# A change to a kernel

A Trainium2 kernel in Tile for eight cores. Each change is traced through the code before it is run; then its result is given, and at the end why.

## The inputs

From the reference program:

~~~python
D_MODEL = 1024
BATCH = 1
SEQ = 512
DEPTH = 2
GRID_W = 64
CTX_LEN = 256
HEAD_DIM = 64
ATTN_W = D_MODEL // 2
N_Q_HEADS = ATTN_W // HEAD_DIM
N_KV_HEADS = max(1, N_Q_HEADS // 4)
GQA_GROUP = N_Q_HEADS // N_KV_HEADS
KV_W = N_KV_HEADS * HEAD_DIM
ROPE_AXIS_DIM = HEAD_DIM // 2
ROPE_THETA = 10000.0
Q_BLOCK = 128
FOURIER_W = D_MODEL // 4
FOURIER_GROUPS = 4
FOURIER_GROUP_DIM = FOURIER_W // FOURIER_GROUPS
HYENA_W = D_MODEL - ATTN_W - FOURIER_W
HYENA_BANDS = 16
HYENA_EMB = 1 + 2 * HYENA_BANDS
HYENA_FILTER_W = 64
HYENA_FAST_DECAY = 0.3
HYENA_SLOW_DECAY = 1.5
HYENA_TARGET = 1e-2
MIX_W = ATTN_W + FOURIER_W + HYENA_W
Q0 = 0
K0 = ATTN_W
V0 = K0 + KV_W
F0 = V0 + KV_W
H0 = F0 + FOURIER_W
IN_W = H0 + 3 * HYENA_W
D_FF = int(math.ceil(8 * D_MODEL / 3 / 128)) * 128
NORM_EPS = 1e-6
kernel_name = 'hybrid_attn_fourier_hyena_dit'
~~~

## The kernel

This version passes the check below. Parts that the changes do not touch are left out, as marked.

~~~python
import math
import ml_dtypes
import numpy as np
from concourse import bass, mybir
F32 = mybir.dt.float32
F16 = mybir.dt.float16
BF16 = mybir.dt.bfloat16
AF = mybir.ActivationFunctionType
OP = mybir.AluOpType
AX = mybir.AxisListType
GROUPS = [list(range(8))]
EPS = 1e-6
def input_shard_spec():
    return {}
def make_constants():
    L = 512
# ... lines 17 to 20 left out
    sc = np.stack([np.cos(odd), np.sin(odd)], axis=1)
    sc = sc.reshape(4, 128, 2, L).transpose(1, 0, 2, 3)
    ev = 2 * np.pi * (np.outer(n, n) % L) / L
    cs = np.stack([np.cos(ev), np.sin(ev)], axis=1)
    cs = cs.reshape(4, 128, 2, L).transpose(1, 0, 2, 3)
    c64 = 2 * np.pi * (np.outer(np.arange(64), np.arange(64)) % 64) / 64.0
    ch = np.concatenate([np.cos(c64), -np.sin(c64)], axis=0) / 8.0
    ch = np.stack([ch[:, 0:32], ch[:, 32:64]], axis=0)
# ... lines 29 to 53 left out
    rope = np.stack([cos, sin], axis=0).reshape(2, 6, 128, 64).transpose(2, 0, 1, 3)
    c = np.ascontiguousarray
    return dict(
        sc=c(sc).astype(np.float16),
        cs=c(cs).astype(np.float16),
        ch=c(ch).astype(np.float16),
        z=c(z),
        dec=dec,
        rope=c(rope).astype(np.float16),
# ... lines 63 to 65 left out
def kernel(tc, ins, outs):
# ... lines 67 to 71 left out
    V, S, P, T, D = nc.vector, nc.scalar, nc.gpsimd, nc.tensor, nc.sync
# ... lines 73 to 78 left out
    ):
        def mm(name, dtype=F32):
            return ps.tile([128, 512 if dtype == F32 else 1024], dtype, tag="mm", bufs=4, name=name)
        def big(name):
            return ps.tile([128, 1024], F32, tag="big", bufs=2, name=name)
        def warm(n):
            pw = mm("p_warm")
            for _ in range(n):
                T.matmul(pw[:], ones16[:], zeros[:], start=True, stop=True)
# ... lines 88 to 90 left out
        box = {}
        def after(token):
            hold[0] = token
# ... lines 94 to 101 left out
        loaded = [None]
        def load(out, in_, eng=None):
            inst = (eng or D).dma_start(out=out, in_=in_)
            if hold[0] is not None:
                tc.add_manual_dep(
                    inst.ins,
                    hold[0].ins.name,
                    mybir.DependencyInfo(mybir.DependencyClass.Sync, mybir.DependencyReason.DATA),
                    reason="loads leave the queues to the exchange",
                )
            loaded[0] = inst
# ... lines 113 to 119 left out
        def start_win(l, w, part=(0, 1)):
# ... lines 121 to 130 left out
        idb = cst.tile([128, 128], BF16, name="idb")
# ... lines 132 to 137 left out
        wma, wma_src = load_wmod(0, 0, 2048, "wf", 1)
        load(out=r0[0:1, :], in_=ins["c"][0:1, ds(pid * 128, 128)])
        load(out=r0[1:2, :], in_=ins["c_ctx"][ds(pid * 128, 128)].unsqueeze(0))
        load(out=idb[:], in_=const["ident"][:, :])
        load(out=xob[0:64, :], in_=ins["x"][0, ds(pid * 64, 64), :])
        load(out=xob[64:96, :], in_=ins["ctx"][0, ds(pid * 32, 32), :])
        load(out=wma, in_=wma_src)
        w_in = [load_win(0), None]
        start_win(0, w_in[0], (0,))
        load(out=rm[:], in_=ins["b_mod"][:, :].rearrange("l (s p) -> (l s) p", p=128))
        load(out=ra[:], in_=ins["g_pre_mix"][:, :].rearrange("l (j p) -> (l j) p", p=128))
# ... lines 149 to 156 left out
        sc = cst.tile([128, 4, 2, 512], F16, name="sc")
        rope = cst.tile([128, 2, 6, 64], F16, name="rope")
        gqk = cst.tile([128, 2, 2, 64], BF16, name="gqk")
        rh = cst.tile([8, 96], BF16, name="rh")
        fd = cst.tile([128, 4, 2, 512], F16, name="fd", tag="cs")
        ch = cst.tile([128, 32], F16, name="ch")
        rf = cst.tile([16, 352], BF16, name="rf")
        load(out=zt[:], in_=const["z"][:, :])
# ... lines 165 to 175 left out
        load(out=w3b[:, 0, :], in_=w3src[:, ds(pid * 32, 32)])
        load(out=w3b[:, 1, :], in_=w3src[:, ds(pid * 32 + 256, 32)])
        load(out=rope[:], in_=const["rope"][:, :, :, :])
        for q, name in enumerate(("g_q", "g_k")):
            load(out=gqk[:, :, q, :], in_=ins[name][:, :].partition_broadcast(128))
        load(out=rh[0:6, :].rearrange("a (g c) -> a g c", g=3), in_=ins["w_hy_conv"][:, :, :].rearrange("l t (g c) -> (l t) g c", g=3)[:, :, ds(pid * 32, 32)])
        load(out=rh[6:8, :].rearrange("a (g c) -> a g c", g=3), in_=ins["b_hy_conv"][:, :].rearrange("l (g c) -> l g c", g=3)[:, :, ds(pid * 32, 32)])
# ... lines 183 to 192 left out
        onesb = cst.tile([128, 1], BF16, name="onesb")
# ... lines 194 to 204 left out
        startup.__enter__()
        csl = cst.tile([128, 2], F16, name="csl")
# ... lines 207 to 226 stand in the diff
            with tc.collective(replica_groups=GROUPS, shared_outs=[ef], sems=1) as cc:
                (recv,) = cc.sems
# ... lines 229 to 238 stand in the diff
            return where
        def pre_gain(mod, l, s_sh, gain):
# ... lines 241 to 256 left out
        def col_sum(p1, col, sq, ntk, js=range(8), first=True, last=True):
# ... lines 258 to 266 left out
        def spread(r, ntk, name):
            dg = wrk.tile([96, 96], F32, name="dg", tag="dg")
            V.tensor_scalar_mul(dg[0:ntk, 0:ntk], ident[0:ntk, 0:ntk], r[0:ntk])
            p2 = mm(name)
# ... lines 271 to 277 stand in the diff
            with tc.collective(replica_groups=GROUPS, shared_outs=[d[:] for d, _ in both], sems=len(both)) as cc:
                incs = [
                    cc.remote_dma_broadcast_einops(
                        d[:].rearrange("p j (r t) -> p j r t", r=8), o[:], remote_sem=sem, repeat="R p j t -> S p j R t"
# ... lines 282 to 287 stand in the diff
        def gained(pre, ntk):
            g = pre[0]
            xg = act.tile([128, 8, 96], F32, name="xg", tag="xg", bufs=1)
            P.tensor_tensor(xg[:, :, 0:64], xc[:, :, 0:64], side(g, 0, 64), OP.mult)
            if ntk == 96:
# ... lines 293 to 299 stand in the diff
            m = act.tile([128, 8, 96], F32, name="mres", tag="mres")
            p1 = mm("p_st")
            with tc.manual_schedule(
                engines={mybir.EngineType.DVE, mybir.EngineType.Pool, mybir.EngineType.Activation, mybir.EngineType.PE}
            ):
# ... lines 305 to 349 left out
                ox = act.tile([128, 8, 64], F16, name="ox", tag="ox", bufs=1)
# ... lines 351 to 358 left out
                if ntk == 96:
                    oc = act.tile([128, 8, 32], F16, name="oc", tag="oc", bufs=1)
                    q = mg[:, :, 64:96]
                    V.tensor_tensor(q, m[:, :, 64:96], side(g, 1, 32), OP.mult)
                    V.tensor_tensor(q, q, over_j(rb1[:, 64:96]), OP.mult)
                    V.tensor_tensor(q, q, xg[:, :, 64:96], OP.add)
# ... lines 365 to 370 stand in the diff
        def filter_hidden():
            rcb = cst.tile([128, 4], F32, name="rcy")
            p = mm("p_rhy", BF16)
# ... lines 374 to 402 left out
            return (h1, h2), lambda _: hidden_stage(1)
        def filter_taps(h2):
# ... lines 405 to 411 stand in the diff
                        p3[:, 64 * t : 64 * t + 64],
                        h2[64 * l : 64 * l + 64, 128 * (t0 + t) : 128 * (t0 + t) + 128],
# ... lines 414 to 424 left out
                ab = wrk.tile([128, 4, 2, 32], F16, name="ab", tag="ab", bufs=3)
                S.activation(ab[:, 0:nt], hd[:, 0:nt], AF.Abs)
# ... lines 427 to 433 stand in the diff
            for case, (ab, nt) in enumerate(abs_):
                for t in range(2 * nt):
                    T.matmul(
                        pn[:, 32 * case : 32 * case + 32],
                        ones16[:],
                        ab[:, t // 2, t % 2, :],
                        start=t == 0,
                        stop=t == 2 * nt - 1,
# ... lines 442 to 453 stand in the diff
                        na = 3 if t < 2 else 2
                        T.matmul(
                            pf[:, 96 * j : 96 * j + 32 * na],
                            fd[:, t, q, 128 * j : 128 * j + 128],
                            pm[:, t, 0:na, q, :],
# ... lines 459 to 464 stand in the diff
            V.tensor_scalar_mul(kn[:].rearrange("p j a c -> p (j a c)"), ki[:].rearrange("p j a c -> p (j a c)"), -1.0)
            for case, l in enumerate((0, 1, 0)):
                V.scalar_tensor_tensor(
                    kr[:, :, case, :],
                    hyb[:, l, :].unsqueeze(1).to_broadcast([128, 4, 32]),
                    1.0 / 32.0,
                    kr[:, :, case, :],
# ... lines 472 to 481 stand in the diff
                gh = g.rearrange("p (a h d) -> p a h d", a=2, h=2)
                so = sg[:, :, q, :].rearrange("p t (a h d) -> p t a h d", a=2, h=2)
                si = rope[:, 1].rearrange("p t (a h d) -> p t a h d", a=2, h=2)
                for h in range(2):
                    behind(token, P.tensor_tensor(
                        so[:, :, :, h, :],
                        si[:, :, :, h, :],
                        gh[:, :, 1 - h, :].unsqueeze(1).to_broadcast([128, 6, 2, 16]),
                        OP.mult,
                    ))
            return cg, sg
# ... lines 493 to 496 left out
        every = act.tile([128, 8, 96], F32, name="everya", tag="gr", bufs=1)
# ... lines 498 to 501 left out
        xg = act.tile([128, 8, 96], F32, name="xg", tag="xg", bufs=1)
        def first_norm():
# ... lines 504 to 508 left out
            T.transpose(p[:, 0:96], rm[:], idb[0:96, 0:96])
            V.tensor_copy(rmc[:], p[:, 0:96])
            p = mm("p_ra", BF16)
# ... lines 512 to 518 stand in the diff
        oc = act.tile([128, 8, 32], F16, name="oc", tag="oc", bufs=1)
        for v, lo, hi, o in ((0, 0, 64, ox), (1, 64, 96, oc)):
# ... lines 521 to 530 stand in the diff
            wf = wts.tile([128, 2, 1024], BF16, tag="wf", bufs=1, name="wf")
            wff = wts.tile([128, 2, 256], BF16, tag="wff", bufs=1, name="wff")
            return wo, wf, wff
        def start_wf(l, w):
            wo, wf, wff = w
            load(out=wff[:], in_=ins["w_fourier"][l, :, :].rearrange("(t p) n -> p t n", p=128))
# ... lines 537 to 544 stand in the diff
            src = ins["w_up"][l, :, :].rearrange("(k p) n -> p k n", p=128)
            for gv in range(2):
                load(out=wu[:, :, gv, :], in_=src[:, :, ds(pid * 352 + gv * 2816, 352)])
# ... lines 548 to 553 left out
        after(box["token"])
        start_win(0, w_in[0], (1,))
# ... lines 556 to 569 stand in the diff
                in_=ins["w_ffn_conv"][:, :, ds(pid * 352 + gv * 2816, 352)].rearrange("l t c -> (l t) c"),
            )
            load(out=rf[12 + 2 * gv : 14 + 2 * gv, :], in_=ins["b_ffn_conv"][:, ds(pid * 352 + gv * 2816, 352)])
        cs = cst.tile([128, 4, 2, 512], F16, name="cs", tag="cs")
# ... lines 574 to 586 stand in the diff
            pt = mm("p_wft", BF16)
            for jt in range(2):
                for it in range(2):
                    T.transpose(
                        pt[:, 256 * jt + 128 * it : 256 * jt + 128 * it + 128],
                        wff[:, it, 128 * jt : 128 * jt + 128],
                        idb[:],
                    )
            S.copy(wft[:].rearrange("p a b -> p (a b)"), pt[:, 0:512])
            tmp = act.tile([128, 2, 1024], F16, tag="gr", bufs=1, name="wfo")
            return wft, tmp
        def fold_part(l, state, it):
            wo, wf, wff = w_out[l]
            wft, tmp = state
            for n in range(2):
                pf = mm("p_wfo")
                for jt in range(2):
                    T.matmul(
                        pf[:],
                        wft[:, jt, 128 * it : 128 * it + 128],
                        wf[:, jt, 512 * n : 512 * n + 512],
                        start=jt == 0,
                        stop=jt == 1,
                    )
                S.copy(tmp[:, it, 512 * n : 512 * n + 512], pf[:])
            for q in range(4):
                D.dma_start(out=wo[64:96, 4 * it + q, :], in_=tmp[32 * q : 32 * q + 32, it, :])
        def fold_fourier(l):
            state = fold_start(l)
            fold_part(l, state, 0)
            fold_part(l, state, 1)
        def conv3(pt, n, w0, w1, w2, b, dst):
            S.activation(dst, pt, AF.Identity, bias=b, scale=w1)
            V.scalar_tensor_tensor(dst[:, 1:n], pt[:, 0 : n - 1], w0, dst[:, 1:n], OP.mult, OP.add)
            V.scalar_tensor_tensor(dst[:, 0 : n - 1], pt[:, 1:n], w2, dst[:, 0 : n - 1], OP.mult, OP.add)
        def alltoall(dst, src):
            with tc.collective(replica_groups=GROUPS, shared_outs=[dst], sems=1) as cc:
                (recv,) = cc.sems
# ... lines 625 to 633 stand in the diff
            mix = act.tile([128, 8, ntk], F16, name="mix", tag="mix", bufs=1)
            def tok(t, j):
# ... lines 636 to 644 stand in the diff
                c0, c1 = (0, 256) if full else (64, 192)
                pa = mm("p_a")
                for u in range(2):
                    for j in range(8):
                        T.matmul(
# ... lines 650 to 695 stand in the diff
                if q == 1:
                    V.tensor_copy(qkt[:, q, 0 : 128 * n], pt[0:64, 0 : 128 * n])
# ... lines 698 to 704 stand in the diff
                qt = qkt[:, 0, 128 * t : 128 * t + 128]
                if t < 4:
                    T.matmul(pss[:, 0:512], qt, qkt[:, 1, 0:512], start=True, stop=True)
# ... lines 708 to 713 left out
                pr = wrk.tile([128, 768], F16, name="pr", tag="pr")
# ... lines 715 to 728 stand in the diff
                live[t] = ptt, sm
            def weigh(t):
                ptt, sm = live.pop(t)
                chunks = range(6) if t < 4 else range(4, 6)
                V.reciprocal(sm[:], sm[:])
                po = mm("p_o")
                for n, c in enumerate(chunks):
                    T.matmul(
                        po[:, 0:64], ptt[:, 128 * n : 128 * n + 128], vf[:, c, 0:64], start=n == 0, stop=n == len(chunks) - 1
                    )
                V.tensor_scalar_mul(o16[:, t, :], po[:, 0:64], sm[:])
            def attn_out(w):
                t0, ntl = ((0, 4), (4, 2))[w]
                lo, hi = ((0, 64), (64, 96))[w]
                pt = mm("p_ot", F16)
# ... lines 744 to 757 stand in the diff
                        col = 128 * j + 64 * q
                        for t in range(4):
                            w = 2 if (t < 2 and l == 0) else 1
                            T.matmul(
                                pd[:, col : col + 32 * w],
                                sc[:, t, q, 128 * j : 128 * j + 128],
                                ut[:, t, 0:w, :].rearrange("p w c -> p (w c)"),
                                start=t == 0,
                                stop=t == 3,
# ... lines 767 to 773 stand in the diff
                pdv = pd[:].rearrange("p (j q w c) -> p j q w c", j=4, q=2, w=2)
                for w in range(nw):
                    case = (l, 2)[w]
# ... lines 777 to 782 left out
                    V.tensor_tensor(t2[:, :, 0, w, :], pdv[:, :, 1, w, :], ki[:, :, case, :], OP.mult)
                    V.tensor_tensor(t2[:, :, 1, w, :], pdv[:, :, 0, w, :], kn[:, :, case, :], OP.mult)
# ... lines 785 to 869 stand in the diff
            for j in range(8):
# ... lines 871 to 877 left out
        def ffn(l, hx, hc, fill):
# ... lines 879 to 881 left out
            rec = act.tile([128, 3, 8, ntk], F16, name="gr", tag="gr", bufs=1)
# ... lines 883 to 931 left out
                        )
# ... lines 933 to 942 stand in the diff
        def fill_mod():
            p = mm("p_rb_", BF16)
            T.transpose(p[:, 0:48], rb[:], idb[0:48, 0:48])
# ... lines 946 to 953 stand in the diff
                pre_gain(mod, 0, 3, rcb[:, 16:24]),
                post_gain(mod, 0, 5, rcb[:, 32:40]),
            ]
            box["xg"] = gained(box[0][2], 96)
        def fill_conv():
            p = mm("p_rf", BF16)
            rcf = cst.tile([128, 3, 16], F32, name="rcf")
            for i in range(3):
                m = 128 if i < 2 else 96
                T.transpose(p[0:m, 16 * i : 16 * i + 16], rf[:, 128 * i : 128 * i + m], idb[0:16, 0:16])
# ... lines 964 to 981 stand in the diff
        wo1 = wts.tile([128, 8, 1024], BF16, tag="wo", bufs=1, name="wmod1")
        wmb = wo1[:].rearrange("p a b -> p (a b)")[:, 0:6144]
# ... lines 984 to 994 stand in the diff
                pre_gain(mod, 1, 3, rcb[:, 24:32]),
                post_gain(mod, 1, 5, rcb[:, 40:48]),
            ]
            box["xg"] = gained(box[1][0], 96)
        pb = ffn(0, hx, hc, fill_mod1)
        after(box["token"])
        w_in[1] = load_win(1)
        w_out[1] = load_wout(1)
# ... lines 1003 to 1023 stand in the diff
        py = mm("p_out", BF16)
        yall = wts.tile([64, 2, 8, 512], BF16, tag="wo", bufs=1, name="yall")
# ... lines 1026 to 1029 left out
        parts = [yall[:, a] for a in range(2)]
        with tc.collective(replica_groups=GROUPS, shared_outs=parts, sems=2) as cc:
            incs = [
                cc.remote_dma_broadcast_einops(
                    parts[a], yb[:, 512 * a : 512 * a + 512], remote_sem=cc.sems[a], repeat="R p f -> S p R f"
# ... lines 1035 to 1037 left out
            for a in range(2):
                cc.wait_inc(cc.sems[a], incs[a], acquire=[parts[a]])
        for a in range(2):
            D.dma_start(out=out[0, :, 512 * a : 512 * a + 512].rearrange("(r p) c -> p r c", p=64), in_=parts[a])
~~~

## The check

Each version is built for the chip and then run in the instruction-level simulator with its race detector on. The run must end, and the outputs must be finite and agree with the reference within bounds. A version can fail by a data race, a semaphore race, a deadlock, NaN or inf, wrong values, a read of memory that it has not written, or a refusal by the build. The simulator fills memory that was never written with NaN and refuses most reads of bytes that still belong to an earlier tile. Tile gives a tile its slot at its first write; tiles of one tag take their slots in the order in which the code first writes them, while other ready work may be reordered; a deadlock over slots is found when the kernel is built.

## Change 1, to the kernel above

~~~diff
--- before.py
+++ after.py
@@ -207,20 +207,16 @@
         p = mm("p_r0", BF16)
         T.transpose(p[:, 0:2], r0[:], idb[0:2, 0:2])
         S.activation(csl[:], p[:, 0:2], AF.Silu)
-        def modulate(parts, every, meanwhile=lambda: None):
+        def modulate_start(parts, every, meanwhile=lambda: None):
             p = mm("p_mod")
             cols = sum(w.shape[1] // 128 for _, _, w in parts)
             mine = cst.tile([128, 2 * cols], F32, name=f"mine{cols}")
-            res = cst.tile([128, cols, 2], F32, name=f"res{cols}")
             c0 = 0
-            where = {}
-            for l, s0, w in parts:
+            for _, _, w in parts:
                 for n in range(w.shape[1] // 128):
                     T.matmul(
                         p[:, 2 * (c0 + n) : 2 * (c0 + n) + 2], w[:, 128 * n : 128 * n + 128], csl[:], start=True, stop=True
                     )
-                    if n % 8 == 0:
-                        where[l, s0 + n // 8] = res[:, c0 + n : c0 + n + 8, :]
                 c0 += w.shape[1] // 128
             V.tensor_copy(mine[:], p[:, 0 : 2 * cols])
             ef = every[:, :, 0 : 2 * cols]
@@ -229,10 +225,17 @@
                 inc = cc.remote_dma_broadcast_einops(ef, mine[:], remote_sem=recv, repeat="R p f -> S p R f")
                 meanwhile()
                 box["token"] = cc.wait_inc(recv, inc, acquire=[ef])
+            return parts, cols, ef
+        def modulate_finish(state):
+            parts, cols, ef = state
+            res = cst.tile([128, cols, 2], F32, name=f"res{cols}")
             V.tensor_reduce(res[:].rearrange("p c v -> p (c v)"), ef.rearrange("p r f -> p f r"), AX.X, OP.add)
             c0 = 0
+            where = {}
             for l, s0, w in parts:
                 n = w.shape[1] // 128
+                for k in range(n // 8):
+                    where[l, s0 + k] = res[:, c0 + 8 * k : c0 + 8 * k + 8, :]
                 b = rmc[:, 48 * l + 8 * s0 : 48 * l + 8 * s0 + n].unsqueeze(2).to_broadcast([128, n, 2])
                 V.tensor_tensor(res[:, c0 : c0 + n, :], res[:, c0 : c0 + n, :], b, OP.add)
                 c0 += n
@@ -271,7 +274,7 @@
             T.matmul(p2[:, 0:ntk], ones32[0:ntk, :], dg[0:ntk, 0:ntk], start=True, stop=True)
             return p2
         NJ = 6
-        def exchange(ox, oc):
+        def exchange(ox, oc, meanwhile=lambda: None):
             hx = act.tile([128, 8, 512], F16, tag="hx", bufs=1, name="hx")
             hc = act.tile([128, 8, 256], F16, tag="hc", bufs=1, name="hc")
             both = [(hx, ox), (hc, oc)][: 1 if oc is None else 2]
@@ -282,6 +285,7 @@
                     )
                     for (d, o), sem in zip(both, cc.sems)
                 ]
+                meanwhile()
                 for (d, _), sem, inc in zip(both, cc.sems, incs):
                     box["token"] = cc.wait_inc(sem, inc, acquire=[d[:]])
             return hx, hc
@@ -293,7 +297,7 @@
                 P.tensor_tensor(xg[:, :, 64:96], xc[:, :, 64:96], side(g, 1, 32), OP.mult)
             return xg
         SPLIT = ((0, 5), (5, 8))
-        def advance(halves, ga, pre, ntk, xg=None, dst=None):
+        def advance(halves, ga, pre, ntk, xg=None, dst=None, table=AF.Silu):
             sq = act.tile([128, 8, 96], BF16, name="sqn", tag="sqn")
             m2 = act.tile([128, 8, 96], BF16, name="m2n", tag="m2", bufs=1)
             xm = act.tile([128, 8, 96], BF16, name="xmn", tag="qn", bufs=1)
@@ -365,6 +369,8 @@
                     V.tensor_tensor(q, q, over_j(rb2[:, 64:96]), OP.mult)
                     V.tensor_tensor(oc[:], q, side(sh, 1, 32), OP.add)
             hx, hc = exchange(ox, oc)
+            touch = cst.tile([1, 1], F32, name="touch", tag="touch", bufs=2)
+            S.activation(touch[:], onesb[0:1, :], table)
             V.tensor_tensor(m[:, :, 0:ntk], m[:, :, 0:ntk], over_j(rs1[:, 0:ntk]), OP.mult)
             V.tensor_tensor(xc[:, :, 0:ntk], xc[:, :, 0:ntk], m[:, :, 0:ntk], OP.add)
             return hx, hc
@@ -405,7 +411,8 @@
             pm = wrk.tile([128, 4, 3, 2, 32], F16, name="pm", tag="ptt")
             snorm = cst.tile([128, 3, 32], F32, name="snorm")
             abs_ = []
-            for case, (l, t0, nt) in enumerate(((0, 0, 4), (1, 0, 4), (0, 4, 2))):
+            def case_taps(case):
+                l, t0, nt = ((0, 0, 4), (1, 0, 4), (0, 4, 2))[case]
                 p3 = mm("p_h3")
                 for t in range(nt):
                     T.matmul(
@@ -427,7 +434,7 @@
                 abs_.append((ab, nt))
                 P.tensor_tensor(pm[:, 0:nt, case, 0, :], hd[:, 0:nt, 0, :], hd[:, 0:nt, 1, :], OP.add)
                 P.tensor_tensor(pm[:, 0:nt, case, 1, :], hd[:, 0:nt, 0, :], hd[:, 0:nt, 1, :], OP.subtract)
-            return pm, snorm, abs_
+            return (pm, snorm, abs_), case_taps
         def filter_norms(taps):
             pm, snorm, abs_ = taps
             pn = mm("p_n")
@@ -442,12 +449,12 @@
                     )
             V.reciprocal(snorm[:].rearrange("p a c -> p (a c)"), pn[:, 0:96])
             V.tensor_scalar_mul(snorm[:], snorm[:], 1.0 / 32.0)
-        def filter_spectra(pm, snorm, abs_):
+        def filter_spectra(pm):
             kr = cst.tile([128, 4, 3, 32], F32, name="kr")
             ki = cst.tile([128, 4, 3, 32], F32, name="ki")
             kn = cst.tile([128, 4, 3, 32], F32, name="kn")
-            sb = snorm[:].rearrange("p a c -> p (a c)").unsqueeze(1).to_broadcast([128, 4, 96])
-            for q, k in ((0, kr), (1, ki)):
+            pfs = []
+            for q in range(2):
                 pf = mm("p_fd")
                 for j in range(4):
                     for t in range(4):
@@ -459,6 +466,11 @@
                             start=t == 0,
                             stop=t == 3,
                         )
+                pfs.append(pf)
+            return kr, ki, kn, pfs
+        def spectra_scaled(snorm, kr, ki, kn, pfs):
+            sb = snorm[:].rearrange("p a c -> p (a c)").unsqueeze(1).to_broadcast([128, 4, 96])
+            for k, pf in zip((kr, ki), pfs):
                 V.tensor_tensor(
                     k[:].rearrange("p j a c -> p j (a c)"), pf[:, 0:384].rearrange("p (j f) -> p j f", j=4), sb, OP.mult
                 )
@@ -472,10 +484,9 @@
                     OP.mult,
                     OP.add,
                 )
-            return kr, ki, kn
         def rope_tables(l, token=None):
-            cg = cst.tile([128, 6, 2, 64], F32, name="cg", tag="cg", bufs=1)
-            sg = cst.tile([128, 6, 2, 64], F32, name="sg", tag="sg", bufs=1)
+            cg = cst.tile([128, 6, 2, 64], F16, name="cg", tag="cg", bufs=1)
+            sg = cst.tile([128, 6, 2, 64], F16, name="sg", tag="sg", bufs=1)
             for q in range(2):
                 g = gqk[:, l, q, :]
                 behind(token, P.tensor_tensor(cg[:, :, q, :], rope[:, 0], g.unsqueeze(1).to_broadcast([128, 6, 64]), OP.mult))
@@ -512,7 +523,7 @@
             T.transpose(p[:, 0:16], ra[:], idb[0:16, 0:16])
             V.tensor_copy(rca[:], p[:, 0:16])
             V.tensor_tensor(xg[:], xc[:], over_j(box["r0"][:, 0:96]), OP.mult)
-        mod = modulate([(0, 0, wma)], every, first_norm)
+        mod = modulate_finish(modulate_start([(0, 0, wma)], every, first_norm))
         r = box["r0"]
         g0, sh0 = pre_gain(mod, 0, 0, rca[:, 0:8])
         ox = act.tile([128, 8, 64], F16, name="ox", tag="ox", bufs=1)
@@ -521,10 +532,14 @@
             q = xg[:, :, lo:hi]
             V.tensor_tensor(q, q, side(g0, v, hi - lo), OP.mult)
             V.tensor_tensor(o[:], q, side(sh0, v, hi - lo), OP.add)
-        hx, hc = exchange(ox, oc)
+        hx, hc = exchange(ox, oc, lambda: box.update(rope=rope_tables(0)))
         hidden, filter_second = filter_hidden()
+        cg, sg = box["rope"]
+        rch = cst.tile([96, 8], F32, name="rch")
+        p = mm("p_rh", BF16)
+        T.transpose(p[0:96, 0:8], rh[:], idb[0:8, 0:8])
+        V.tensor_copy(rch[:], p[0:96, 0:8])
         filter_second(hidden)
-        taps = filter_taps(hidden[1])
         startup.__exit__(None, None, None)
         def load_wout(l):
             wo = wts.tile([128, 8, 1024], F16, tag="wo", bufs=1, name="wo")
@@ -537,8 +552,8 @@
             load(out=wf[:], in_=ins["w_out"][l, 512:768, :].rearrange("(t p) n -> p t n", p=128))
         def start_wout(l, w):
             wo, wf, wff = w
-            load(out=wo[0:64, :, :], in_=ins["w_out"][l, 0:512, :].rearrange("(s p) n -> p s n", p=64), eng=P)
-            load(out=wo[96:128, :, :], in_=ins["w_out"][l, 768:1024, :].rearrange("(s p) n -> p s n", p=32), eng=P)
+            load(out=wo[0:64, :, :], in_=ins["w_out"][l, 0:512, :].rearrange("(s p) n -> p s n", p=64))
+            load(out=wo[96:128, :, :], in_=ins["w_out"][l, 768:1024, :].rearrange("(s p) n -> p s n", p=32))
         def load_wup(l):
             return wts.tile([128, 8, 2, 352], BF16, tag="wu", bufs=1, name="wu")
         def start_wup(l, wu):
@@ -556,14 +571,13 @@
         load(out=ch[:], in_=const["ch"][ds(pid % 2, 1), :, :].rearrange("o p c -> p (o c)"))
         load(out=hyb[:], in_=ins["hy_bias"][:, ds(pid * 32, 32)].partition_broadcast(128))
         w_out = [load_wout(0), None]
-        start_wf(0, w_out[0])
         load(out=fd[:], in_=const["fd"][:, :, :, :])
         load(out=sc[:], in_=const["sc"][:, :, :, :])
+        start_wf(0, w_out[0])
         wmb, wmb_src = load_wmod(0, 2048, 6144, "wd", 3)
         load(out=wmb, in_=wmb_src)
         for n, name in enumerate(("g_post_mix", "g_pre_ffn", "g_post_ffn")):
             load(out=rb[16 * n : 16 * n + 16, :], in_=ins[name][:, :].rearrange("l (j p) -> (l j) p", p=128))
-        after(loaded[0])
         for gv in range(2):
             load(
                 out=rf[6 * gv : 6 * gv + 6, :],
@@ -574,13 +588,7 @@
         load(out=cs[:], in_=const["cs"][:, :, :, :])
         start_wout(0, w_out[0])
         w_up = [load_wup(0), None]
-        start_wup(0, w_up[0])
         w_down = [[], []]
-        cg, sg = rope_tables(0)
-        rch = cst.tile([96, 8], F32, name="rch")
-        p = mm("p_rh", BF16)
-        T.transpose(p[0:96, 0:8], rh[:], idb[0:8, 0:8])
-        V.tensor_copy(rch[:], p[0:96, 0:8])
         def fold_start(l):
             wo, wf, wff = w_out[l]
             wft = wts.tile([128, 2, 256], BF16, tag="wft", bufs=1, name="wft")
@@ -625,9 +633,11 @@
                 inc = cc.remote_dma_broadcast_einops(dst, src, remote_sem=recv, rearrange="R p S f -> S p R f")
                 box["token"] = cc.wait_inc(recv, inc, acquire=[dst])
         def mixer(*args):
-            with tc.manual_schedule(engines={mybir.EngineType.PE}):
+            with tc.manual_schedule(
+                engines={mybir.EngineType.PE, mybir.EngineType.DVE, mybir.EngineType.Activation, mybir.EngineType.Pool}
+            ):
                 return mixer_body(*args)
-        def mixer_body(l, hx, hc, cg, sg, fill):
+        def mixer_body(l, hx, hc, cg, sg):
             wa, wh = w_in[l]
             ntk = 96 if l == 0 else 64
             nw = 2 if l == 0 else 1
@@ -636,9 +646,11 @@
                 if t < 4:
                     return hx[:, j, 128 * t : 128 * t + 128]
                 return hc[:, j, 128 * (t - 4) : 128 * (t - 3)]
-            vf = act.tile([128, 6, 128], F16, name="vf", tag="vf", bufs=1)
+            av = act.tile([128, 6, 256], F16, name="av", tag="av", bufs=1)
+            vf = av[:, :, 128:256]
             qk = act.tile([128, 6, 2, 64], F16, name="qk", tag="qk", bufs=1)
-            for b in range(3):
+            live = {}
+            def project(b):
                 full = l == 0 or b < 2
                 q0 = 0 if full else 1
                 nq = 2 - q0
@@ -650,46 +662,62 @@
                             pa[:, 256 * u + c0 : 256 * u + c1], tok(2 * b + u, j), wa[:, j, c0:c1], start=j == 0, stop=j == 7
                         )
                 pv = pa[:].rearrange("p (u c) -> p u c", u=2)
-                pq = pv[:, :, c0:128].rearrange("p u (q d) -> p u q d", d=64)
+                bs = slice(2 * b, 2 * b + 2)
                 sq = wrk.tile([128, 2, nq, 64], F32, name="sq", tag="sqq")
-                S.activation(sq[:], pq, AF.Square)
-                S.copy(vf[:, 2 * b : 2 * b + 2, 0 : c1 - 128], pv[:, :, 128:c1])
+                S.activation(sq[:], pv[:, :, c0:128].rearrange("p u (q d) -> p u q d", d=64), AF.Square)
+                S.copy(av[:, bs, c0:c1], pv[:, :, c0:c1])
                 ssq = wrk.tile([128, 2 * nq], F32, name="ssq", tag="ssq")
                 V.tensor_reduce(ssq[:], sq[:].rearrange("p t q d -> p (t q) d"), AX.X, OP.add)
                 P.tensor_scalar(ssq[:], ssq[:], 1.0 / 64, EPS, OP.mult, OP.add)
                 P.tensor_tensor(ssq[:], ssq[:], mhalf[:, 0 : 2 * nq], OP.pow)
+                live[b] = ssq, q0, nq
+            def rotate(b):
+                ssq, q0, nq = live[b]
                 bs = slice(2 * b, 2 * b + 2)
-                m1 = wrk.tile([128, 2, nq, 64], F32, name="m1", tag="m1q")
-                m2 = wrk.tile([128, 2, nq, 64], F32, name="m2", tag="m2q")
+                pq = av[:, bs, 64 * q0 : 128].rearrange("p u (q d) -> p u q d", d=64)
+                m1 = wrk.tile([128, 2, nq, 64], F16, name="m1", tag="m1q")
+                m2 = wrk.tile([128, 2, nq, 64], F16, name="m2", tag="m2q")
                 V.tensor_tensor(m1[:], pq, cg[:, bs, q0:2, :], OP.mult)
-                for u in range(2):
-                    qh = pq[:, u].rearrange("p q (a h d) -> p (q a) h d", a=2, h=2)
-                    shv = sg[:, 2 * b + u, q0:2, :].rearrange("p q (a h d) -> p (q a) h d", a=2, h=2)
-                    mh = m2[:, u].rearrange("p q (a h d) -> p (q a) h d", a=2, h=2)
-                    for h in range(2):
-                        V.tensor_tensor(mh[:, :, h, :], qh[:, :, 1 - h, :], shv[:, :, h, :], OP.mult)
+                qh = av[:, bs, 64 * q0 : 128].rearrange("p u (a h d) -> p u a h d", h=2, d=16)
+                shv = sg[:, bs, q0:2, :].rearrange("p u q (a h d) -> p u (q a) h d", a=2, h=2)
+                mh = m2[:].rearrange("p u q (a h d) -> p u (q a) h d", a=2, h=2)
+                for h in range(2):
+                    V.tensor_tensor(mh[:, :, :, h, :], qh[:, :, :, 1 - h, :], shv[:, :, :, h, :], OP.mult)
                 V.tensor_tensor(m1[:], m1[:], m2[:], OP.add)
+                live[b] = ssq, q0, nq, m1
+            def scale(b):
+                ssq, q0, nq, m1 = live.pop(b)
                 V.tensor_tensor(
-                    qk[:, bs, q0:2, :].rearrange("p t q d -> p t q d"),
+                    qk[:, 2 * b : 2 * b + 2, q0:2, :],
                     m1[:],
                     ssq[:].rearrange("p (t q) -> p t q", q=nq).unsqueeze(3).to_broadcast([128, 2, nq, 64]),
                     OP.mult,
                 )
-                if b == 1 and l == 0:
-                    filter_norms(taps)
             hw = [rch[:, 3 * l + n : 3 * l + n + 1] for n in range(3)] + [rch[:, 6 + l : 7 + l]]
             cx = act.tile([96, 512], F32, name="cx", tag="cx", bufs=1)
             cc_ = act.tile([96, 256], F32, name="cc_", tag="cc_", bufs=1)
             u16 = act.tile([32, 768], F16, name="u16", tag="u16", bufs=1)
-            for dst, n, off, src in ((cx, 512, 0, hx), (cc_, 256, 512, hc))[:nw]:
+            phs = {}
+            HW = ((cx, 512, 0, hx), (cc_, 256, 512, hc))
+            def hyena_in(w):
+                dst, n, off, src = HW[w]
                 ph = mm("p_h")
                 for j in range(8):
                     T.matmul(ph[0:96, 0:n], wh[:, j, :], src[:, j, :], start=j == 0, stop=j == 7)
-                conv3(ph[0:96, 0:n], n, hw[0], hw[1], hw[2], hw[3], dst[:])
+                phs[w] = ph
+                S.activation(dst[:], ph[0:96, 0:n], AF.Identity, bias=hw[3], scale=hw[1])
+            def hyena_conv(w, part):
+                dst, n, off, src = HW[w]
+                pt = phs[w][0:96, 0:n]
+                if part == 0:
+                    V.scalar_tensor_tensor(dst[:, 1:n], pt[:, 0 : n - 1], hw[0], dst[:, 1:n], OP.mult, OP.add)
+                else:
+                    V.scalar_tensor_tensor(dst[:, 0 : n - 1], pt[:, 1:n], hw[2], dst[:, 0 : n - 1], OP.mult, OP.add)
+            def hyena_gate(w):
+                dst, n, off, src = HW[w]
                 V.tensor_tensor(u16[:, off : off + n], dst[32:64, :], dst[64:96, :], OP.mult)
             qkt = act.tile([64, 2, 768], F16, name="qkt", tag="qkt", bufs=1)
-            nq = 6 if l == 0 else 4
-            for q, n in ((1, 6), (0, nq)):
+            def heads(q, n):
                 pt = mm("p_qkt", F16)
                 for t in range(n):
                     T.transpose(pt[0:64, 128 * t : 128 * t + 128], qk[:, t, q, :], id16[:])
@@ -698,7 +726,6 @@
                 else:
                     S.copy(qkt[:, q, 0 : 128 * n], pt[0:64, 0 : 128 * n])
             o16 = act.tile([128, 6, 64], F16, name="o16", tag="o16", bufs=1)
-            live = {}
             def scores(t):
                 wid = 768 if t < 4 else 256
                 pss = big("p_s")
@@ -715,14 +742,14 @@
                 sm = wrk.tile([128, 1], F32, name="sm", tag="sm", bufs=3)
                 S.activation(pr[:, 0:wid], pss[:, 0:wid], AF.Exp, bias=mx[:], scale=0.125, accum_out=sm[:])
                 live[t] = pr, sm
-            def flip(t):
+            def flip(t, eng):
                 pr, sm = live[t]
                 n = 6 if t < 4 else 2
                 ppt = mm("p_pt", F16)
                 for i in range(n):
                     T.transpose(ppt[:, 128 * i : 128 * i + 128], pr[:, 128 * i : 128 * i + 128], id16[:])
                 ptt = wrk.tile([128, 768], F16, name="ptt", tag="ptt")
-                if t == 1:
+                if eng is V:
                     V.tensor_copy(ptt[:, 0 : 128 * n], ppt[:, 0 : 128 * n])
                 else:
                     S.copy(ptt[:, 0 : 128 * n], ppt[:, 0 : 128 * n])
@@ -744,14 +771,15 @@
                 for t in range(ntl):
                     T.transpose(pt[0:64, 128 * t : 128 * t + 128], o16[:, t0 + t, :], id16[:])
                 V.tensor_copy(mix[0:64, :, lo:hi], pt[0:64, 0 : 128 * ntl].rearrange("p (r t) -> p r t", r=8))
-            def hyena_forward():
+            ut = act.tile([128, 4, 2, 32], F16, name="ut", tag="ut", bufs=1)
+            def hyena_turn():
                 pu = mm("p_ut", F16)
-                ut = act.tile([128, 4, 2, 32], F16, name="ut", tag="ut", bufs=1)
                 for t in range(6 if l == 0 else 4):
                     T.transpose(pu[:, 32 * t : 32 * t + 32], u16[:, 128 * t : 128 * t + 128], id16[0:32, 0:32])
                 V.tensor_copy(ut[:, :, 0, :], pu[:, 0:128].rearrange("p (t c) -> p t c", c=32))
                 if l == 0:
                     V.tensor_copy(ut[:, 0:2, 1, :], pu[:, 128:192].rearrange("p (t c) -> p t c", c=32))
+            def hyena_forward():
                 pd = mm("p_dft")
                 for j in range(4):
                     for q in range(2):
@@ -767,7 +795,7 @@
                             )
                 return pd
             def hyena_middle(pd):
-                kr, ki, kn = spectra
+                kr, ki, kn, _ = box["spectra"]
                 ab = act.tile([128, 4, 2, 2, 32], F16, name="yab", tag="yab", bufs=1)
                 t1 = act.tile([128, 4, 2, 2, 32], F32, name="t1", tag="m1", bufs=1)
                 t2 = act.tile([128, 4, 2, 2, 32], F32, name="t2", tag="m2", bufs=1)
@@ -785,85 +813,153 @@
                     P.tensor_tensor(ab[:, :, :, w, :], t1[:, :, :, w, :], t2[:, :, :, w, :], OP.add)
                 return ab
             def hyena_back(ab, w):
-                if w < nw:
-                    n = (512, 256)[w]
-                    py = mm("p_y")
-                    for j in range(4):
-                        for q in range(2):
-                            T.matmul(
-                                py[96:128, 0:n],
-                                ab[:, j, q, w, :],
-                                sc[:, j, q, 0:n],
-                                start=j == 0 and q == 0,
-                                stop=j == 3 and q == 1,
-                            )
-                    dst = (cx, cc_)[w]
-                    lo, hi = ((0, 64), (64, 96))[w]
-                    V.scalar_tensor_tensor(
-                        mix[96:128, :, lo:hi],
-                        py[96:128, 0:n].rearrange("p (r t) -> p r t", r=8),
-                        1.0 / 16.0,
-                        dst[0:32, :].rearrange("p (r t) -> p r t", r=8),
-                        OP.mult,
-                        OP.mult,
-                    )
+                n = (512, 256)[w]
+                py = mm("p_y")
+                for j in range(4):
+                    for q in range(2):
+                        T.matmul(
+                            py[96:128, 0:n],
+                            ab[:, j, q, w, :],
+                            sc[:, j, q, 0:n],
+                            start=j == 0 and q == 0,
+                            stop=j == 3 and q == 1,
+                        )
+                dst = (cx, cc_)[w]
+                lo, hi = ((0, 64), (64, 96))[w]
+                V.scalar_tensor_tensor(
+                    mix[96:128, :, lo:hi],
+                    py[96:128, 0:n].rearrange("p (r t) -> p r t", r=8),
+                    1.0 / 16.0,
+                    dst[0:32, :].rearrange("p (r t) -> p r t", r=8),
+                    OP.mult,
+                    OP.mult,
+                )
             gg = act.tile([128, 768], F16, name="gg", tag="gg", bufs=1)
-            def fourier(w):
-                if w < nw:
-                    n = (512, 256)[w]
-                    t0, ntl = ((0, 4), (4, 2))[w]
-                    pg = mm("p_g")
-                    for q in range(2):
-                        for t in range(ntl):
-                            rhs = cs[:, t, q, :] if w == 0 else cs[:, t, q, 0:512:2]
-                            T.matmul(
-                                pg[64 * q : 64 * q + 64, 0:n], vf[:, t0 + t, 64:128], rhs, start=t == 0, stop=t == ntl - 1
-                            )
-                    S.activation(gg[:, 512 * w : 512 * w + n], pg[:, 0:n], AF.Copy, scale=1.0 / math.sqrt(n))
-                    pq = mm("p_fy")
-                    T.matmul(pq[64:96, 0:n], ch[:], gg[:, 512 * w : 512 * w + n], start=True, stop=True)
-                    lo, hi = ((0, 64), (64, 96))[w]
-                    S.copy(mix[64:96, :, lo:hi], pq[64:96, 0:n].rearrange("p (r t) -> p r t", r=8))
-            scores(0)
-            scores(1)
+            def fourier_in(w):
+                n = (512, 256)[w]
+                t0, ntl = ((0, 4), (4, 2))[w]
+                pg = mm("p_g")
+                for q in range(2):
+                    for t in range(ntl):
+                        rhs = cs[:, t, q, :] if w == 0 else cs[:, t, q, 0:512:2]
+                        T.matmul(pg[64 * q : 64 * q + 64, 0:n], vf[:, t0 + t, 64:128], rhs, start=t == 0, stop=t == ntl - 1)
+                S.activation(gg[:, 512 * w : 512 * w + n], pg[:, 0:n], AF.Copy, scale=1.0 / math.sqrt(n))
+            def fourier_out(w):
+                n = (512, 256)[w]
+                pq = mm("p_fy")
+                T.matmul(pq[64:96, 0:n], ch[:], gg[:, 512 * w : 512 * w + n], start=True, stop=True)
+                lo, hi = ((0, 64), (64, 96))[w]
+                S.copy(mix[64:96, :, lo:hi], pq[64:96, 0:n].rearrange("p (r t) -> p r t", r=8))
+            touch = cst.tile([1, 1], F32, name="touch", tag="touch", bufs=2)
             if l == 0:
-                spectra.extend(filter_spectra(*taps))
-            pd = hyena_forward()
-            fill(0)
-            flip(0)
-            fill(1)
-            ab = hyena_middle(pd)
-            scores(2)
-            weigh(0)
-            flip(1)
-            scores(3)
-            weigh(1)
-            hyena_back(ab, 0)
-            flip(2)
-            weigh(2)
-            fill(2)
-            hyena_back(ab, 1)
-            if l == 0:
+                taps, case_taps = filter_taps(hidden[1])
+                project(0)
+                rotate(0)
+                case_taps(0)
+                project(1)
+                scale(0)
+                rotate(1)
+                case_taps(1)
+                project(2)
+                scale(1)
+                rotate(2)
+                case_taps(2)
+                S.activation(touch[:], onesb[0:1, :], AF.Exp)
+                hyena_in(0)
+                scale(2)
+                filter_norms(taps)
+                hyena_in(1)
+                hyena_conv(0, 0)
+                heads(1, 6)
+                heads(0, 6)
+                hyena_conv(0, 1)
+                scores(0)
+                scores(1)
+                box["spectra"] = filter_spectra(taps[0])
+                hyena_gate(0)
+                hyena_conv(1, 0)
+                hyena_conv(1, 1)
+                hyena_gate(1)
+                flip(0, S)
+                scores(2)
+                hyena_turn()
+                weigh(0)
+                flip(1, V)
+                spectra_scaled(taps[1], *box["spectra"])
+                scores(3)
+                weigh(1)
+                pd = hyena_forward()
+                box["rope"] = rope_tables(1)
+                flip(2, S)
                 scores(4)
-            flip(3)
-            fourier(0)
-            weigh(3)
-            if l == 0:
+                ab = hyena_middle(pd)
+                weigh(2)
+                flip(3, V)
                 scores(5)
-            attn_out(0)
-            if l == 0:
-                flip(4)
+                fill_mod()
+                weigh(3)
+                hyena_back(ab, 0)
+                flip(4, S)
+                attn_out(0)
+                hyena_back(ab, 1)
+                weigh(4)
+                flip(5, V)
+                fourier_in(0)
+                weigh(5)
+                fold = fold_start(l)
+                fourier_in(1)
+                fourier_out(0)
+                attn_out(1)
+                fold_part(l, fold, 0)
+                fourier_out(1)
+            else:
+                project(0)
+                rotate(0)
+                project(1)
+                scale(0)
+                rotate(1)
+                hyena_in(0)
+                project(2)
+                scale(1)
+                rotate(2)
+                hyena_conv(0, 0)
+                fold = fold_start(l)
+                scale(2)
+                hyena_conv(0, 1)
+                heads(1, 6)
+                heads(0, 4)
+                hyena_gate(0)
+                fold_part(l, fold, 0)
+                scores(0)
+                hyena_turn()
+                scores(1)
+                fold_part(l, fold, 1)
+                pd = hyena_forward()
+                flip(0, S)
+                scores(2)
+                ab = hyena_middle(pd)
+                weigh(0)
+                flip(1, V)
+                scores(3)
+                fourier_in(0)
+                weigh(1)
+                flip(2, S)
+                hyena_back(ab, 0)
+                weigh(2)
+                fourier_out(0)
+                flip(3, V)
+                warm(2)
+                weigh(3)
                 warm(1)
-                fourier(1)
-                weigh(4)
-                warm(2)
-                flip(5)
-                warm(1)
-                weigh(5)
-                warm(1)
-                attn_out(1)
+                attn_out(0)
             rec = act.tile([128, 8, ntk], F16, name="mixr", tag="mixr", bufs=1)
             alltoall(rec[:], mix[:])
+            if l == 0:
+                fold_part(l, fold, 1)
+                fill_gains()
+                fill_conv()
+            else:
+                box["xg"] = gained(box[1][2], 64)
             warm(5)
             wo = w_out[l][0]
             pb = [half("p_mix"), half("p_mix")]
@@ -933,10 +1029,11 @@
             up(0)
             alltoall(rec[:, 0], gt[:, 0, :, 0:ntk])
             up(1)
-            fill()
             alltoall(rec[:, 1], gt[:, 1, :, 0:ntk])
+            fill(0)
             up(2)
             alltoall(rec[:, 2], gt[:, 2, :, 0:ntk])
+            fill(1)
             for i in range(3):
                 down(i)
             return pb
@@ -946,8 +1043,11 @@
             rcb = cst.tile([128, 48], F32, name="rcb")
             V.tensor_copy(rcb[:], p[:, 0:48])
             box["rcb"] = rcb
-            every = act.tile([128, 8, 96], F32, name="everyb", tag="gr", bufs=1)
-            mod = modulate([(0, 2, wmb)], every)
+            every = act.tile([128, 8, 96], F32, name="everyb", tag="sq", bufs=1)
+            box["mod"] = modulate_start([(0, 2, wmb)], every)
+        def fill_gains():
+            rcb = box["rcb"]
+            mod = modulate_finish(box["mod"])
             box[0] = [
                 None,
                 post_gain(mod, 0, 2, rcb[:, 0:8]),
@@ -964,18 +1064,10 @@
                 V.tensor_copy(rcf[0:m, i, :], p[0:m, 16 * i : 16 * i + 16])
             box["rcf"] = rcf
         spectra = []
-        def fill0(step):
-            if step == 0:
-                box["fold"] = fold_start(0)
-                fold_part(0, box["fold"], 0)
-            elif step == 1:
-                fold_part(0, box["fold"], 1)
-                fill_mod()
-            else:
-                fill_conv()
-        pb = mixer(0, hx, hc, cg, sg, fill0)
+        pb = mixer(0, hx, hc, cg, sg)
         rcf = box["rcf"]
         after(box["token"])
+        start_wup(0, w_up[0])
         w_down[0].append(load_wdown(0, 0))
         hx, hc = advance(pb, box[0][1], box[0][2], 96, box["xg"])
         after(box["token"])
@@ -984,11 +1076,14 @@
         load(out=wmb, in_=ins["w_mod"][1, ds(pid * 128, 128), :])
         for i in (1, 2):
             w_down[0].append(load_wdown(0, i))
-        cg, sg = rope_tables(1, box["token"])
-        def fill_mod1():
+        cg, sg = box["rope"]
+        def fill_mod1(step):
+            if step == 0:
+                every = act.tile([128, 8, 96], F32, name="every1", tag="mres")
+                box["mod"] = modulate_start([(1, 0, wmb)], every)
+                return
             rcb = box["rcb"]
-            every = act.tile([128, 8, 96], F32, name="every1", tag="mres")
-            mod = modulate([(1, 0, wmb)], every)
+            mod = modulate_finish(box["mod"])
             box[1] = [
                 pre_gain(mod, 1, 0, rca[:, 8:16]),
                 post_gain(mod, 1, 2, rcb[:, 8:16]),
@@ -1003,21 +1098,17 @@
         start_wf(1, w_out[1])
         start_win(1, w_in[1])
         start_wout(1, w_out[1])
-        hx, hc = advance(pb, box[0][3], box[1][0], 96, box["xg"])
-        fold_fourier(1)
+        hx, hc = advance(pb, box[0][3], box[1][0], 96, box["xg"], table=AF.Exp)
         after(box["token"])
         w_up[1] = load_wup(1)
         start_wup(1, w_up[1])
         for i in range(2):
             w_down[1].append(load_wdown(1, i))
-        def fill1(step):
-            if step == 1:
-                box["xg"] = gained(box[1][2], 64)
-        pb = mixer(1, hx, hc, cg, sg, fill1)
+        pb = mixer(1, hx, hc, cg, sg)
         after(box["token"])
         w_down[1].append(load_wdown(1, 2))
         hx, hc = advance(pb, box[1][1], box[1][2], 64, box["xg"])
-        pb = ffn(1, hx, hc, lambda: None)
+        pb = ffn(1, hx, hc, lambda step: None)
         yt = act.tile([128, 8, 64], BF16, name="yt")
         advance(pb, box[1][3], None, 64, dst=yt)
         yb = act.tile([64, 1024], BF16, name="yb", tag="xob")
~~~

### Trace

1. Hunks in order.
- `modulate` splits into `modulate_start` (PE, `mine`, collective into `ef`) and `modulate_finish` (`res`, `where`).
- `exchange` gains `meanwhile`.
- `advance` gains `table` and a `touch` tile (`cst`, 2 slots).
- `filter_taps` yields a per-case function; `filter_spectra` splits, holding two `mm` banks in `pfs`.
- `cg`/`sg` become F16; `rope_tables(0)` and `rch` move earlier; the taps move past `startup.__exit__`.
- `start_wout` goes from P to D; `start_wf`, `start_wup` and one `after` move or go.
- `mixer` pins PE, DVE, Activation and Pool; `av` replaces `vf`; its phases are reordered.
- `everyb` moves from tag `gr` to `sq`; the fills are split; ffn calls `fill(0)` and `fill(1)`.

2. `modulate`. Columns: 2048/128 = 16, 4096/128 = 32, 6144/128 = 48, so `res16`, `res32`, `res48` stay distinct. For `(0, 2, wmb)`, n = 32 and k = 0..3 gives `where[0, 2..5]` at columns 0, 8, 16, 24; the old `n % 8 == 0` rule gave the same. The tuple carries `parts, cols, ef` under the names that are unpacked. `fill_mod` reads `wmb` when called, while it is still the 4096-wide tile. `fill_gains` needs `box["rcb"]` and `box["mod"]`, both set by `fill_mod`, which layer 0 calls before `alltoall`. Closed.

3. `exchange` with `rope_tables(0)`. `box["rope"]` is set inside the collective and unpacked right after it. `rope` and `gqk` are loaded earlier in the text. `token=None` was already the default passed to `behind`. The Pool products read only `rope` and `gqk`, so they need nothing from the exchange being waited on.

4. `touch`. `S.activation(touch[:], onesb[0:1, :], table)` writes [1,1] F32 from [1,1] BF16 in SBUF, legal for ScalarE. Nobody reads it, so a slot frees after its writer. In layer 1's mixer the tile is never written and takes no slot, as `hc` does when `oc is None`. The Trainium skill's page on activation LUTs says a table switch costs time; a table not active would give wrong results, but the compiler back end places loads, so an added Exp or Silu changes no value.

5. Taps after `startup.__exit__`. Does `startup` own memory that the taps read? Its definition is left out. The printed allocations after its `__enter__` use `cst`, `act`, `wrk`, `wts` and, through `mm`, `ps`, none of which it closes visibly. No printed line shows a lost tile; the point stays a residue.

6. PSUM slots: can four fixed orders deadlock on the 4 `mm` slots? Live tiles in text order, layer 0: each `pa` is last read by `S.copy(av...)` inside `project`. `p3` is consumed inside `case_taps` as far as printed. `hyena_in(0)` holds ph0, `filter_norms` adds pn and frees it at the reciprocal, `hyena_in(1)` holds ph1, and each `heads` adds one: at most 3. `hyena_conv(0, 1)` frees ph0. `filter_spectra` gives ph1, pf0, pf1: 3. `hyena_conv(1, 1)` frees ph1 before `flip(0, S)`. Then pf0, pf1 plus one of ppt0, pu, po0, ppt1: 3. `spectra_scaled` frees both. `pd` spans `flip(2, S)` and `scores(4)`: 2. Never above 4, and every freeing read precedes in text the write that could need the slot. Layer 1: ph0 spans `project(2)` and `fold_start`: 2; pd spans `flip(0, S)`: 2. `big` tiles are finished within each `scores`. No cycle.

7. Work tiles. `ssq`: at `project(1)` two are live; `project(2)` follows `scale(0)`, so again two. `m1`: `scale(b)` precedes `rotate(b+1)`, so one. `sm` has 3 slots: `scores(2)` before `weigh(0)` makes 3; `scores(3)` after `weigh(0)` holds 1, 2, 3; `scores(4)` after `weigh(1)` holds 2, 3, 4; `scores(5)` after `weigh(2)` holds 3, 4, 5. `pr` is freed by its flip: at most 2, as before. `ab` has 3 slots for 3 cases. `pm` shares tag `ptt`; its last reader `filter_spectra` precedes the first `ptt` write in `flip(0, S)`. The `wrk` default count is left out, but the passing order already wrote `scores(0)` and `scores(1)` before `flip(0)`, so it is likely at least 2.

8. The shared dict `live`: keys 0..2 from `project`, popped by `scale`. `scale(2)` precedes `scores(0)` in both layers, so no tuple is confused.

9. `av` contents. Layer 0 writes columns 0:256. Layer 1, b = 2: c0 = 64, c1 = 192 writes `av[:, 4:6, 64:192]`; readers are k at 64:128 and v at 128:192. Fourier columns 192:256 are read for t = 4, 5 only by `fourier_in(1)`, which layer 1 omits. Written everywhere it is read.

10. `rotate` shapes. With q0 = 0, `qh` is [128, 2, 4, 2, 16], `shv` the same by merging q (64) with a (32), `mh` the same; fixing h leaves free steps 256/32/1 on `av` and 128/32/1 on `sg` and `m2`: three free dims. Is that too many? The passing Pool product in `rope_tables` has 6 (step 0), 2, 16 on its broadcast operand, likewise three, and the `tensor_tensor` layout is described as three 3-D patterns with partitions carried separately. With q0 = 1, a = 2 on all sides. Both SBUF inputs start at partition 0, so no quadrant mismatch.

11. Precision. q and k round to F16, as do the gained cosines and products; the normalising factor remains F32 in `ssq`, and `qk` was already F16. A few roundings near 2^-11 before another F16 rounding are modest. Both halves add elementwise, with no F16 reduction.

12. `fd` and `cs` share a tag. The cs load needs fd free, whose last reader is `filter_spectra` inside the mixer; this was already later in text than the load. What now sits behind it on D is `start_wout`, whose data is used only after `alltoall`, and `fourier_in(0)` reads cs well after the spectra. Nothing before `filter_spectra` needs a load printed after cs. No cycle.

13. `gr`, `sq`, `mres`, `wo`. `gr` order: `everya`, fold `tmp` 0, ffn `rec`, `tmp` 1, ffn `rec`; `tmp` 0 ends at `fold_part(l, fold, 1)`, before ffn. `fold_part` reaches rows 64:96 of `wo` by DMA, before `wo` is multiplied. `wf`/`wff` are reloaded only after ffn(0). `everyb` lives until `fill_gains`; other users of `sq` are left out. `every1` lives from `fill(0)` to `fill(1)`, before the next `advance`.

14. `cg`/`sg` single slot: `rope_tables(1)` follows `rotate(2)` in text, and layer 1 takes `box["rope"]` later. `xg` single slot: each `gained` follows the previous `advance`. `fill_conv` sets `box["rcf"]` before `rcf = box["rcf"]`.

15. Moving ffn's fill after the second `alltoall` keeps one order on all cores.

16. Data order: `hyena_turn` follows both gates in layer 0 and `hyena_gate(0)` in layer 1; `hyena_forward` follows the turn; `hyena_middle` follows `spectra_scaled`, and layer 1 uses only SBUF `kr`, `ki`, `kn`. `heads` follow `scale(2)`; each `attn_out` follows its last `weigh`. All `mix` rows are filled: 0:64, 64:96, 96:128.

17. Space: `av` adds 1536 bytes per partition, `cg` and `sg` save 1536 each, and `m1`, `m2` halve. No growth of note.

18. Weighing. No fault was found. The riskiest access is the two held `pfs` banks under pinned engines, closed by `hyena_conv(1, 1)` and `spectra_scaled` lying before any fifth `mm` tile. Residue: `startup`, the tags of the filter's hidden tiles, and `sq`. The forecast is a pass.

Verdict before the run: it passes the check (chance of passing: 77 in 100).

### Result

The version was refused by the build.

~~~text
ValueError: only gpsimd can initiate dmas that cast (dtypes that differ, or float32r to float32r), but attempted to cast in_=AP(tensor=DRamTensorHandle(name='w_out', shape=VecI64([2, 1024, 1024]), dtype=dt.bfloat16, base_partition=0, manual_sbuf_range=None, manual_base_name=None, donated_from=None), offset=0, ap=[[1024, 64], [65536, 8], [1, 1024]], const_val=None, runtime_checks=(), dep_tracking_offset=None) to out=AP(tensor=Tile(name='wo_324', shape=VecI64([128, 8, 1024]), dtype=dt.float16, base_partition=0, manual_sbuf_range=None, manual_base_name=None, donated_from=None), offset=0, ap=[[8192, 64], [1024, 8], [1, 1024]], const_val=None, runtime_checks=(), dep_tracking_offset=None)
~~~

## Trying a fix

The message refuses a DMA that casts: `in_` is `w_out`, bfloat16, offset 0, pattern 64 by 8 by 1024, and `out` is the tile `wo_324`, float16. That is the first load of `start_wout` for `l` = 0: rows 0:512 split into 8 slices of 64 partitions, into `wo[0:64, :, :]`, while `load_wout` declares `wo` as F16. `load` issues from `(eng or D)`, and `D` is `nc.sync`. The change dropped `eng=P` from this line and the next, so both casts moved from GpSimd to the sync queue; only GpSimd may cast during a DMA. The second line, rows 768:1024 into `wo[96:128, :, :]`, has the same slip. Step 1 lists the move without comparing dtypes. A repair can issue both from `P`. Making `wo` BF16 instead would alter the F16 operands and the fold's F16 DMA into rows 64:96. The `wf` and `wff` loads fill BF16 tiles.

~~~diff
--- before.py
+++ after.py
@@ -553,6 +553,6 @@
         def start_wout(l, w):
             wo, wf, wff = w
-            load(out=wo[0:64, :, :], in_=ins["w_out"][l, 0:512, :].rearrange("(s p) n -> p s n", p=64))
-            load(out=wo[96:128, :, :], in_=ins["w_out"][l, 768:1024, :].rearrange("(s p) n -> p s n", p=32))
+            load(out=wo[0:64, :, :], in_=ins["w_out"][l, 0:512, :].rearrange("(s p) n -> p s n", p=64), eng=P)
+            load(out=wo[96:128, :, :], in_=ins["w_out"][l, 768:1024, :].rearrange("(s p) n -> p s n", p=32), eng=P)
         def load_wup(l):
             return wts.tile([128, 8, 2, 352], BF16, tag="wu", bufs=1, name="wu")
~~~

Both casting loads return to the queue that issued them in the passing kernel, so the refusal goes. They add no tile and no byte. Pool is now pinned inside the mixer, but the loads stand before it in the text and `wo` is free at layer 0. What remains are faults the build had not reached: slot order under four pinned engines, the tag `sq` for `everyb`, and the memory of `startup`. A pass is more likely than not. Chance of passing: 66 in 100.

The patched version passed the check.

The pass confirms that only the two `w_out` loads stood in the way; the patched version was not run on a chip. The patch cures the fault for the check: GpSimd may make the casts. It gives up the move of these loads to `D`, and Pool issues them again. The same function serves layer 1, so no other printed place needs mending. The two restored arguments were not tested apart.

## Why change 1 failed

A DMA whose source and destination dtypes differ may be started only by gpsimd. The rule comes from the build's message, and the Trainium skill's DMA page gives it too: a cast during DMA is tied to the software descriptor path, issued from GpSimd. Before the change, `eng=P` on both loads of `start_wout` protected them, for both layers.

On a chip. The build refuses this version, so no program exists and nothing reaches a chip.

The trace in hindsight. Step 12 is where the forecast failed. It took up the moved load with "What now sits behind it on D is `start_wout`" and tested only slot order and when the data is used. It assumed, without checking dtypes, that a load which P could issue D could issue too. Step 1 had recorded "`start_wout` goes from P to D", yet no step asked what P alone may do.

The printed code gave both dtypes. `start_wf` loads rows 512:768 of the same `ins["w_out"]` into BF16 `wf` with no `eng`, hence on D, in a kernel that passes; by the cast rule the source must be BF16. `load_wout` shows `wo` as `F16`. The pair differs, so `eng=P` was required, not a scheduling choice.

The conclusion in step 18, "No fault was found", falls with it. A recount of the bank and space totals in steps 6, 7 and 17 finds no disagreement. The patched version keeps the reordered phases and passes, so the residue that step 18 named, such as `startup` and `sq`, hid no fault that the check finds.

To carry over. When a change moves a DMA from gpsimd to the sync or scalar queue, compare source and destination dtypes first, taking an unprinted input dtype from another load of the same tensor on a queue that cannot cast. If they differ, or if both are float32r, which the message counts as a cast too, leave the DMA on gpsimd or take the cast out of it.
